# A change to a kernel

A Trainium2 kernel in Tile. Each change is traced through the code before it is run; then its result is given, and at the end why.

## The inputs

From the reference program:

~~~python
D_MODEL = 1024
BATCH = 1
SEQ = 256
DEPTH = 1
CHUNK = 64
HEAD_DIM = 64
N_BRANCH = 4
BRANCH_WIDTH = D_MODEL // N_BRANCH
CONV_WIDTH = 3
SC_WIDTH = BRANCH_WIDTH
SB_HEADS = BRANCH_WIDTH // HEAD_DIM
SB_WIDTH = SB_HEADS * HEAD_DIM
SB_BLOCK = 128
RW_HEADS = BRANCH_WIDTH // HEAD_DIM
RW_WIDTH = RW_HEADS * HEAD_DIM
RW_DECAY_LORA = 64
RW_A_LORA = 64
RW_GATE_LORA = 128
RW_GN_EPS = 64e-5
RW_DECAY_SCALE = math.exp(-0.5)
SG_GROUPS = 4
SG_WIDTH = BRANCH_WIDTH
SG_GROUP_WIDTH = SG_WIDTH // SG_GROUPS
SG_CHUNK = 128
D_FF = ((8 * D_MODEL // 3 + 127) // 128) * 128
RMS_EPS = 1e-6
LN_EPS = 1e-5
SC_OFF = 0
SB_OFF = SC_OFF + 3 * SC_WIDTH
RW_OFF = SB_OFF + 3 * SB_WIDTH
RW_COLS = 3 * RW_WIDTH + RW_DECAY_LORA + RW_A_LORA + RW_GATE_LORA
SG_OFF = RW_OFF + RW_COLS
GATE_OFF = SG_OFF + 2 * SG_WIDTH
IN_COLS = GATE_OFF + N_BRANCH * D_MODEL
N_META = 16
NORM_EPS = 1e-6
SSM_WIDTH = D_MODEL // 2
SSM_GROUP = 16
SSM_GROUPS = SSM_WIDTH // SSM_GROUP
SSM_STATE = 64
def setup_inputs(seed=0):
    out = dict(first_inputs(seed))
    for name, value in second_inputs(seed + 1).items():
        if name != "x":
            out[name + "_2"] = value
    return out
def setup_inputs(seed=0):
    import zlib
    import numpy as np
    out = dict(_drawn_inputs(seed))
    spreads = {}
    factors = {'rw_w2': 2.784,
     'rw_a0': 4.538,
     'rw_k_k': 29.028,
     'rw_k_a': 4.3,
     'rw_gn_g': 4.486,
     'rw_gn_b': 8.0,
     'sg_ln_g': 8.0,
     'sg_ln_b': 46.047,
     'sg_b': 4.116,
     'ssm_a_re_2': 64.0,
     'ssm_a_im_2': 41.152,
     'ssm_log_dt_2': 42.104,
     'ssm_b_re_2': 50.36,
     'ssm_b_im_2': 51.648,
     'ssm_c_re_2': 50.368,
     'ssm_c_im_2': 51.184,
     'ssm_w_glu_2': 9.986,
     'ssm_b_glu_2': 64.0,
     'ml_conv_b_2': 3.068,
     'ml_norm_g_2': 4.722,
     'norm2_g_2': 13.486,
     'final_norm_g_2': 7.885,
     'ml_skip_2': 3.424}
    for name, (base, spread) in spreads.items():
        noise = np.random.default_rng([zlib.crc32(name.encode()), seed]).standard_normal(out[name].shape)
        drawn = base * np.exp(spread * noise) if base else spread * noise
        out[name] = jnp.asarray(drawn.astype(out[name].dtype))
    for name, factor in factors.items():
        out[name] = (out[name] * factor).astype(out[name].dtype)
    return out
~~~

## The kernel

This version passes the check below. Parts that the changes do not touch are left out, as marked.

~~~python
import math
import numpy as np
import concourse.bass as bass
import concourse.tile as tile
from concourse import mybir
F32 = mybir.dt.float32
F32R = mybir.dt.float32r
U32 = mybir.dt.uint32
AF = mybir.ActivationFunctionType
ALU = mybir.AluOpType
AX = mybir.AxisListType
PSUM = bass.MemoryType.PSUM
P = 128
D = 1024
T1 = 256
NM = 16
T2 = T1 + NM
DFF = 2816
NFF = DFF // P
DECAY = math.exp(-0.5)
NE = 128
TOPK = 16
BIG = 1.0e30
NORM_EPS = 1e-6
RW_ORDER = (6, 2, 3, 0, 1, 4, 5, 7)
BR_ORDER = (0, 1, 3, 2)
RATE = 1.3
RATE2 = 2.0
DEBUG = False
def _tiles(w, nts, kts, order):
    k, n = w.shape
    t = w.reshape(k // P, P, n // P, P)[:, :, nts][kts]
    t = t.transpose(2, 0, 1, 3) if order == "nk" else t.transpose(0, 2, 1, 3)
    return t.reshape(-1, P, P)
def _segments():
    k8 = list(range(8))
    segs = [("rw", "w_in", [12 + n for n in RW_ORDER], k8, "nk")]
    segs.append(("sbqk", "w_in", [6, 7, 8, 9], k8, "nk"))
    segs.append(("sbv", "w_in", [10, 11], k8, "kn"))
    segs.append(("sgv", "w_in", [22, 23], k8, "kn"))
    segs.append(("sgu", "w_in", [20, 21], k8, "nk"))
    segs.append(("sc", "w_in", [2, 4, 0, 3, 5, 1], k8, "nk"))
    for b in BR_ORDER:
        m = ("sc_out", "sb_out", "rw_out", "sg_out")[b]
        pair = [(f"gate{b}", "w_in", [24 + b * 8 + n for n in k8], k8, "nk"), (f"br{b}", m, k8, [0, 1], "nk")]
        segs += pair[::-1] if b == BR_ORDER[-1] else pair
    segs.append(("wo", "w_o", k8, k8, "nk"))
    for i in range(NFF + 1):
        if i < NFF:
            segs.append((f"up{i}", "w_up", [i, NFF + i], k8, "nk"))
        if i:
            segs.append((f"dn{i - 1}", "w_down", k8, [i - 1], "kn"))
    w2 = "w_in_2"
    segs.append(("us", w2, [0, 1, 2, 3], k8, "nk"))
    segs.append(("xm", w2, [4 + n for n in k8], k8, "nk"))
    segs.append(("zm0", w2, [12, 13, 14, 15], k8, "kn"))
    segs.append(("zm1", w2, [16, 17, 18, 19], k8, "kn"))
    segs.append(("gs", w2, [20 + n for n in k8], k8, "nk"))
    segs.append(("gm", w2, [28 + n for n in k8], k8, "nk"))
    segs.append(("glu", "ssm_w_glu_2", [0, 1, 2, 3], [0, 1, 2, 3], "nk"))
    segs.append(("so", "w_ssm_out_2", k8, [0, 1, 2, 3], "nk"))
    segs.append(("mo", "w_ml_out_2", k8, k8, "nk"))
    segs.append(("w2", "w_out_2", k8, k8, "nk"))
    segs.append(("pq", "peer_w_q_2", list(range(16)), k8, "nk"))
    return segs
SEGS = _segments()
SEG_BASE = {}
_n = 0
for _s in SEGS:
    SEG_BASE[_s[0]] = _n
    _n += len(_s[2]) * len(_s[3])
N_TILES = _n
N_UNITS = N_TILES // 8
COLS = [
# ... lines 75 to 79 left out
COL = {}
# ... lines 81 to 84 left out
N_COLS = _c
ROWS = [("rw_w0", 256), ("rw_gn_g", 256), ("rw_gn_b", 256), ("sg_ln_g", 256), ("sg_ln_b", 256)]
ROW = {}
# ... lines 88 to 91 left out
N_ROWS = _c
# ... lines 93 to 95 left out
    same = (a // 64) == (b // 64)
# ... lines 97 to 116 left out
def _constants2():
    r = np.arange(P)
    sel = np.zeros((P, 4, P))
    for h in range(4):
        sel[h, h] = 1
    fsel = np.zeros((P, 4))
    fsel[4 + np.arange(4), np.arange(4)] = 1
    out = {"le": r[:, None] <= r[None, :], "le16": r[:, None] <= r[None, :] + NM, "sel": sel.reshape(P, -1), "fsel": fsel}
    return {k: np.asarray(v, np.float32) for k, v in out.items()}
# ... lines 126 to 132 left out
def _s5_layout(one):
    lam = np.stack([one("ssm_a_re_2"), one("ssm_a_im_2"), np.repeat(one("ssm_log_dt_2")[:, None], 64, 1)])
    lam = lam.reshape(3, 16, P).transpose(2, 0, 1).reshape(P, 48)
    bp, cp = np.zeros((P, 2, 16, 32), np.float32), np.zeros((P, 2, 16, 32), np.float32)
    for i, z in enumerate(("re", "im")):
        b, c = one(f"ssm_b_{z}_2"), one(f"ssm_c_{z}_2")
        for g in range(32):
            q, e = g // 2, g % 2
            bp[e * 64:(e + 1) * 64, i, q, e * 16:(e + 1) * 16] = b[g]
            cp[e * 64:(e + 1) * 64, i, q, e * 16:(e + 1) * 16] = c[g].T
    d = np.tile(one("ssm_d_2").reshape(16, 32).T, (4, 1))
    return np.concatenate([lam, bp.reshape(P, -1), cp.reshape(P, -1), d], 1)
def _ml_layout(one):
    def fm(w):
        return w.reshape(8, P, 4).transpose(1, 0, 2).reshape(P, 32)
# ... lines 148 to 157 left out
_CST = _constants()
CST = {}
# ... lines 160 to 163 left out
N_CST = _c
def _layout(x):
    f = {k: np.asarray(v) for k, v in x.items()}
    def one(name):
        a = f[name]
        return a if name.startswith("final_norm_g") else a[0]
    def fm(a):
        n, t = a.shape[1] // P, a.shape[0]
        return np.ascontiguousarray(a.T.reshape(n, P, t).transpose(1, 0, 2))
# ... lines 173 to 192 left out
    def __init__(self, t):
        self.t, self.at = t, 0
    def a(self, *shape):
        n = int(np.prod(shape))
        assert self.at + n <= 4096, self.at + n
        v = self.t[:, self.at:self.at + n]
        self.at += n
        if len(shape) == 2:
            v = v.rearrange("p (a b) -> p a b", a=shape[0])
        elif len(shape) == 3:
            v = v.rearrange("p (a b c) -> p a b c", a=shape[0], b=shape[1])
        return v
def _bc(ap, axis, n):
    v = ap.unsqueeze(axis)
    shape = list(v.shape)
    shape[axis] = n
    return v.to_broadcast(shape)
class _K:
    def __init__(self, ctx, tc, I):
        self.tc, self.nc, self.I = tc, tc.nc, I
        self.misc = ctx.enter_context(tc.tile_pool(name="misc", bufs=1))
        self.bigp = ctx.enter_context(tc.tile_pool(name="big", bufs=8))
        self.g8p = ctx.enter_context(tc.tile_pool(name="g8", bufs=3))
        self.wp = ctx.enter_context(tc.tile_pool(name="w", bufs=4))
        self.dram = ctx.enter_context(tc.tile_pool(name="dram", bufs=1, space=bass.MemoryType.DRAM))
        self.pl = ctx.enter_context(tc.tile_pool(name="pl", bufs=4, space=PSUM))
        self.pd = ctx.enter_context(tc.tile_pool(name="pd", bufs=2, space=PSUM))
        self.src = [I["W"][u] for u in range(N_UNITS)] + [I["U"][i] for i in range(NE)] + [I["V"][i] for i in range(NE)]
        self.raw, self.units, self.done = [], {}, 0
        self.at = -1
        self.bg, self.credit, self.rate = [], 0.0, RATE
        self.half = None
        self.n = 0
    def name(self, s):
        self.n += 1
        return f"{s}{self.n}"
    def big(self, s, dt=F32):
        return _Space(self.bigp.tile([P, 4096], dt, name=self.name(s), tag="big"))
    def g8(self, s, shape=(8, T2), dt=F32):
        return self.g8p.tile([P, *shape], dt, name=self.name(s), tag="g8")
    def ps(self, s):
        return self.pl.tile([P, 512], F32, name=self.name(s), tag="pl")
    def ps2(self, s):
        self.half = None
        return self.pd.tile([P, 1024], F32, name=self.name(s), tag="pd")
    def pm_(self, s):
        if self.half is None:
            t = self.ps2(s)
            self.half = t[:, 512:]
            return t[:, :512]
        t, self.half = self.half, None
        return t
    def load(self, end):
        while len(self.raw) < min(end, len(self.src)):
            raw = self.wp.tile([P, 8, P], F32, name=self.name("wr"), tag="wr", bufs=4)
            self.nc.sync.dma_start(raw, self.src[len(self.raw)])
            self.raw.append(raw)
    def enter(self, u):
        self.at = u
        for v in range(u + 1, u + 4):
            self.load(v)
            self.ahead(v)
        self.load(u + 7)
        self.units.pop(u - 2, None)
        self.tick()
    def ahead(self, end):
        nc = self.nc
        while self.done < min(end, len(self.raw)):
            raw = self.raw[self.done]
            hi = self.wp.tile([P, 8, P], F32R, name=self.name("wh"), tag="wh", bufs=4)
            nc.scalar.copy(hi, raw)
            lo = self.wp.tile([P, 8, P], F32R, name=self.name("wl"), tag="wl", bufs=4)
            nc.vector.tensor_tensor(lo, raw, hi.bitcast(F32), ALU.subtract)
            self.units[self.done] = hi, lo
            self.raw[self.done] = None
            self.done += 1
    def tick(self):
        self.credit = min(self.credit + self.rate, 2 * self.rate)
        for gen in list(self.bg):
            if self.credit <= 0:
                break
            c = next(gen, None)
            if c is None:
                self.bg.remove(gen)
                if DEBUG:
                    print("done", gen.__name__, "at unit", self.at)
            else:
                self.credit -= c
    def start(self, gen):
        self.bg.append(gen)
        return gen
    def finish(self, gen):
        if gen in self.bg:
            n = sum(1 for _ in gen)
            self.bg.remove(gen)
            if DEBUG:
                print("left", gen.__name__, n, "at unit", self.at)
    def stream(self, u):
        if u > self.at:
            self.enter(u)
        return self.units[u]
    def unit(self, i):
        u, j = divmod(i, 8)
        return self.stream(u) + (j,)
    def w(self, seg, i):
        hi, lo, j = self.unit(SEG_BASE[seg] + i)
        return hi[:, j], lo[:, j]
    def mm3(self, out, wh, wl, ah, al, first, last):
        mm = self.nc.tensor.matmul
        mm(out, wh, ah, start=first, stop=False)
        mm(out, wh, al, start=False, stop=False)
        mm(out, wl, ah, start=False, stop=last)
    def lin(self, seg, i0, kt, hi, lo, out):
        for k in range(kt):
            wh, wl = self.w(seg, i0 + k)
            self.mm3(out, wh, wl, hi(k), lo(k), k == 0, k == kt - 1)
    def lin_nat(self, seg, hi, lo, outs, tsl, n2=2, kt=8, i0=0):
        mm = self.nc.tensor.matmul
        for k in range(kt):
            b = SEG_BASE[seg] + i0 + k * n2
            wh, wl, j = self.unit(b)
            rh = wh[:, j:j + n2].rearrange("p a b -> p (a b)")
            rl = wl[:, j:j + n2].rearrange("p a b -> p (a b)")
            for o, s in zip(outs, tsl):
                mm(o, hi(k)[:, s], rh, start=k == 0, stop=False)
                mm(o, hi(k)[:, s], rl, start=False, stop=False)
                mm(o, lo(k)[:, s], rh, start=False, stop=k == kt - 1)
    def split(self, hi, lo, src):
        self.nc.scalar.copy(hi, src)
        self.nc.vector.tensor_tensor(lo, src, hi.bitcast(F32), ALU.subtract)
    def pre(self, hi, lo, x, g):
        self.nc.scalar.activation(hi, x, AF.Copy, scale=g)
        self.nc.vector.scalar_tensor_tensor(lo, x, g, hi.bitcast(F32), ALU.mult, ALU.subtract)
    def square(self, k, x):
        s = self.misc.tile([P, T2], F32, name=self.name("sq"), tag="hn" if k else "rs", bufs=2 if k else 1)[:, :T1]
        self.nc.scalar.activation(s, x, AF.Square)
        if k == 0:
            self.part = [s, None]
        elif k < 7:
            self.nc.gpsimd.tensor_tensor(self.part[0], self.part[0], s, ALU.add)
        else:
            self.part[1] = s
    def rstd(self):
        nc = self.nc
        ms = self.ps("ms")[:, :T1]
        for i, s in enumerate(self.part):
            nc.tensor.matmul(ms, self.ones, s, start=i == 0, stop=i == 1)
        rs = self.misc.tile([P, T2], F32, name=self.name("rs"), tag="rs")
        nc.scalar.activation(rs[:, :T1], ms, AF.Sqrt, bias=self.eps, scale=1.0 / D)
        nc.vector.reciprocal(rs[:, :T1], rs[:, :T1])
        return rs[:, :T1]
    def normed(self, x, g, rs, hi, lo, T):
        for k in range(8):
            h = self.misc.tile([P, T2], F32, name=self.name("hn"), tag="hn", bufs=2)[:, :T]
            self.nc.vector.scalar_tensor_tensor(h, x[:, k], self.cols[:, g + k:g + k + 1], rs, ALU.mult, ALU.mult)
            self.split(hi[:, k, :T], lo[:, k, :T], h)
            yield 0.8
def _prep(K, dump):
    nc, I, cols = K.nc, K.I, K.cols
    g = nc.gpsimd
    act, mm, tp = nc.scalar.activation, nc.tensor.matmul, nc.tensor.transpose
    tt, ts, stt = nc.vector.tensor_tensor, nc.vector.tensor_scalar, nc.vector.scalar_tensor_tensor
    EW, CX, TT, ZZ, BX = (K.big(f"s5{i}") for i in range(5))
# ... lines 356 to 369 left out
    def expand(w, e, dst):
        g.tensor_tensor(dst.rearrange("p (a b) -> p a b", b=4), _bc(w[:, 4 * e:4 * e + 4], 1, 32), _bc(msk, 2, 4), ALU.mult)
    K.s5 = ew, cx, tz, z2, tmp, pw, u4
    K.mlf = TT, M5, mp, nqk, wv, fold, ex, expand
# ... lines 374 to 376 left out
    B = raw[:, 48:1072].rearrange("p (a b c) -> p a b c", a=2, b=16)
    C = raw[:, 1072:2096].rearrange("p (a b c) -> p a b c", a=2, b=16)
# ... lines 379 to 384 left out
    for _ in range(4):
        yield 0.1
    v = [sc[:, i] for i in range(32)]
    dt, rho, th, n, r, sn, cs_, hs, den, kr, ki, u, w = v[:13]
    act(dt, ld, AF.Exp)
    tt(rho, lr, dt, ALU.mult)
    tt(th, li, dt, ALU.mult)
    act(rho, rho, AF.Exp)
    ts(n, th, 1.0 / (2 * math.pi), 12582912.0, ALU.mult, ALU.add)
# ... lines 394 to 402 left out
    act(hs, r, AF.Sin, scale=0.5)
# ... lines 404 to 419 left out
    tt(w, u, li, ALU.mult)
    tt(ki, ki, w, ALU.subtract)
    tt(kr, kr, den, ALU.mult)
    tt(ki, ki, den, ALU.mult)
    yield 0.4
    def cmul(dr, di, xr_, xi, yr, yi, a, b, f):
        f(a, xr_, yr, ALU.mult)
        f(b, xi, yi, ALU.mult)
        f(dr, a, b, ALU.subtract)
        f(a, xr_, yi, ALU.mult)
        f(b, xi, yr, ALU.mult)
        f(di, a, b, ALU.add)
# ... lines 432 to 454 left out
    for _ in range(18):
        yield 0.1
    for i in range(2):
        for q4 in range(4):
            pt = K.ps("pt")
            for j in range(4):
                mm(pt[:, j * P:(j + 1) * P], bx[i][:, 4 * q4 + j].rearrange("p a b -> p (a b)"), K.ident, start=True, stop=True)
            nc.scalar.copy(ew[:, 4 * q4:4 * q4 + 4, i], pt.rearrange("p (a b) -> p a b", a=4))
            yield 0.1
    pk = K.ps("pk")
# ... lines 465 to 492 left out
def _block2(K, X, eps, dump, stop):
    nc, I, cols = K.nc, K.I, K.cols
    g = nc.gpsimd
    act, mm, tp = nc.scalar.activation, nc.tensor.matmul, nc.tensor.transpose
    tt, ts, stt = nc.vector.tensor_tensor, nc.vector.tensor_scalar, nc.vector.scalar_tensor_tensor
    scopy, vcopy = nc.scalar.copy, nc.vector.tensor_copy
    xr = X[:, :, NM:]
    ew, cx, tz, z2, tmp, pw, u4 = K.s5
    y4 = tmp[:, 0:1024].rearrange("p (a b) -> p a b", a=16)
    TT, M5, mp, nqk, wv, fold, ex, expand = K.mlf
    def col(name, i=0):
        return cols[:, COL[name] + i:COL[name] + i + 1]
# ... lines 505 to 507 left out
    M1, M2 = (K.big(f"ml{i}") for i in range(2))
    xp, xc = M1.a(8, 275), M2.a(8, T2)
    us = M2.a(4, 4, 68)
    yv = M1.a(4, T1)
    vx = M5.a(3, 4, 257)
    hb = K.misc.tile([P, 4], F32, name="hbglu")
    ts(hb, cols[:, COL["ssm_b_glu_2"]:COL["ssm_b_glu_2"] + 4], 0.5, None, ALU.mult)
    nc.gpsimd.memset(xp[:, :, 0:3], 0.0)
    dg = K.misc.tile([P, 4, P], F32, name="dg", tag="ix")
# ... lines 517 to 532 left out
    def spread():
        pq = K.ps("pq")
        for j in (2, 3, 0, 1):
            mm(pq[:, j * P:(j + 1) * P], K.ones, dg[:, j], start=True, stop=True)
        scopy(qq[:, NM:], pq[:, 256:512])
        r2b = K.misc.tile([P, T2], F32, name="r2b", tag="rs")[:, :T1]
        scopy(r2b, pq[:, 0:256])
        return r2b
    def residual(r2b):
        for k in range(8):
            stt(xr[:, k], xr[:, k], col("final_norm_g", k), r2b, ALU.mult, ALU.mult)
            yield 0.4
    wait = []
    for n in range(4):
        p = K.ps("us")
        K.lin("us", n * 8, 8, hh, hl, p[:, :T2])
        wait.append((n, p))
        if n == 0:
# ... lines 551 to 553 left out
        if n >= 2:
            for n, p in wait:
                v = lambda z: z.rearrange("p (j t) -> p t j", t=4)
                tt(us[:, n], v(p[:, :T2]), v(qq), ALU.mult)
            wait = []
    def ssm():
        yield 0.1
        du = K.dram.tile([P, 1088], F32, name="du")
# ... lines 562 to 576 left out
        K.bg.sort(key=[ml_, sc, res].index)
        K.e_done = True
# ... lines 579 to 593 left out
        N = 68
        for i, d in enumerate(lv):
            m = len(range(2 * d - 1, N, 2 * d))
            if m:
                yield from step(i, slice(2 * d - 1, N, 2 * d), slice(d - 1, d - 1 + 2 * d * (m - 1) + 1, 2 * d))
        for i, d in reversed(list(enumerate(lv))):
            m = len(range(3 * d - 1, N, 2 * d))
            if m:
                yield from step(i, slice(3 * d - 1, N, 2 * d), slice(2 * d - 1, 2 * d - 1 + 2 * d * (m - 1) + 1, 2 * d))
        for h in range(2):
            p = K.pm_("py")
# ... lines 605 to 612 left out
        dy = K.dram.tile([P, 1024], F32, name="dy")
# ... lines 614 to 622 left out
        K.R1 = K.big("s5r", F32R)
        K.yh, K.yl = K.R1.a(4, T1), K.R1.a(4, T1)
        K.split(K.yh, K.yl, yv)
        yield 1.1
    def xm(n):
        p = K.ps("xm")
        K.lin("xm", n * 8, 8, hh, hl, p[:, :T2])
        tt(xp[:, n, 3:], p[:, :T2], qq, ALU.mult)
        act(xc[:, n], xp[:, n, 3:], AF.Identity, bias=col("ml_conv_b_2", n), scale=col("ml_conv_w_2", 24 + n))
        K.xm = n
    K.xm, K.e_done = -1, False
    KT_ = [(0, P, 0), (P, P, 1), (2 * P, NM, 2)]
    GR = K.misc.tile([P, 4 * T2], F32, name="GR", tag="ix")
    ssq = K.misc.tile([P, 16], F32, name="ssq")
    K.hz_done = False
    def memory():
        for n in range(8):
# ... lines 640 to 642 left out
            for j in range(3):
                stt(c, xp[:, n, j:j + T2], col("ml_conv_w_2", 8 * j + n), c, ALU.mult, ALU.add)
            yield 1.25
            if n % 4 == 3:
                act(xc[:, n - 3:n + 1], xc[:, n - 3:n + 1], AF.Silu)
        dump("xc", xc)
        while not K.e_done:
            yield 0.1
        for t0, w, i in KT_:
            g.memset(vx[:w, i, :, 256:257], 1.0)
        for e in range(8):
# ... lines 654 to 656 left out
            p = K.pm_("pk")
            mm(p[:, :T2], ex[:, e % 2], xc[:, e], start=True, stop=True)
            act(kT[:, e], p[:, :T2], AF.Copy, scale=1.0 / 16)
            p = K.pm_("pv")
            for t0, w, i in KT_:
                mm(p[:w, i * P:(i + 1) * P], xp[:, e, 3 + t0:3 + t0 + w], ex[:, 2], start=True, stop=True)
            o = (e % 2) * P
            scopy(vx[:, 0:2, e // 2, o:o + P], p[:, 0:2 * P].rearrange("p (a b) -> p a b", a=2))
            scopy(vx[:NM, 2, e // 2, o:o + P], p[:NM, 2 * P:3 * P])
        pg = K.pm_("pg")
        for e in range(8):
            mm(pg[:8, :T2], fold[:, 0, e], xc[:, e], start=e == 0, stop=False)
        for e in range(8):
            mm(pg[:8, :T2], fold[:, 1, e], xp[:, e, 3:], start=False, stop=e == 7)
        ga, gl, gB, gM = (GR[:, i * T2:(i + 1) * T2] for i in range(4))
        act(ga[:8], pg[:8, :T2], AF.Identity, bias=mp[:8, 480:481])
        act(gl[:8], ga[:8], AF.Abs)
        act(gl[:8], gl[:8], AF.Exp, scale=-1.0)
        act(gl[:8], gl[:8], AF.Ln, bias=1.0)
        stt(gl[:8], ga[:8], 0.0, gl[:8], ALU.min, ALU.subtract)
        yield 0.4
        pf = K.pm_("pf")
        mm(pf[:4, :T2], cs("fsel")[:8], gl[:8], start=True, stop=True)
        scopy(gB[:4], pf[:4, :T2])
        scan = nc.vector.tensor_tensor_scan
        one = K.ones[:4, 0:1].to_broadcast([4, T2])
        scan(gB[:4], one, gB[:4], 0.0, ALU.mult, ALU.add)
        tt(gl[:4], ga[:4], gB[:4], ALU.subtract)
        scan(gM[:4], one, gl[:4], 0.0, ALU.mult, ALU.max)
        tt(gB[:4], gB[:4], gM[:4], ALU.add)
        act(gB[:4], gB[:4], AF.Exp, scale=-1.0)
        gc = K.misc.tile([P, 20], F32, name="gcol")
        yield 0.4
        pt = K.pm_("pt")
        for t0, w, i in KT_:
            o = (0, 4, 16)[i]
            tp(pt[:w, o:o + 4], gl[:4, t0:t0 + w], K.ident[:4, :4])
        for t in range(2):
            tp(pt[:, 8 + t * 4:12 + t * 4], gB[:4, NM + t * P:NM + (t + 1) * P], K.ident[:4, :4])
        vcopy(gc[:, 0:16], pt[:, 0:16])
        vcopy(gc[:NM, 16:20], pt[:NM, 16:20])
        while not K.hz_done:
            yield 0.1
        act(hz, hz, AF.Copy, bias=0.5, scale=0.5)
        for e in range(8):
            act(xs[:, e], xc[:, e, NM:], AF.Copy, scale=col("ml_skip_2", e))
        K.R2 = K.big("mlr", F32R)
        K.oh, K.ol = oh, ol = K.R2.a(8, T1), K.R2.a(8, T1)
# ... lines 705 to 707 left out
        for h in range(4):
            pm = K.pm_("pM")
            mm(pm[:, :T1], cs("sel")[:4, h * P:(h + 1) * P], gM[:4, NM:], start=True, stop=True)
            for w, m, q in ((w0, pm[:, :T1], gc[:, h:h + 1]), (w1[:, a1:], pm[:, a1:T1], gc[:, 4 + h:5 + h]),
                            (w2[:, a1:], pm[:NM, a2:T1], gc[:NM, 16 + h:17 + h])):
                ts(w, m, q, 0.0, ALU.subtract, ALU.max)
                act(w, w, AF.Exp, scale=-1.0)
            yield 1.0
# ... lines 716 to 718 left out
            p0, p1 = K.pm_("pS"), K.pm_("pS")
            for o, s0, n, t0 in ((p0[:, :T1], 0, P, 0), (p1[:, 0:T1 - a1], P, P, a1), (p1[:NM, 256:256 + NM], 2 * P, NM, a2)):
                for c in range(2):
                    e = 2 * h + c
                    mm(o, kT[:, e, s0:s0 + n], xc[:, e, NM + t0:], start=c == 0, stop=c == 1)
            tt(w0, w0, p0[:, :T1], ALU.mult)
            tt(w1[:, a1:], w1[:, a1:], p1[:, 0:T1 - a1], ALU.mult)
            tt(w2[:, a1:], w2[:, a1:], p1[:NM, 256:256 + NM], ALU.mult)
            yield 1.2
            for t in range(2):
# ... lines 729 to 732 left out
                if t:
                    mm(o, w1[:, q], vx[:, 1, h], start=False, stop=False)
                    mm(o, w2, vx[:NM, 2, h], start=False, stop=True)
                else:
                    mm(o, w1[:NM, q], vx[:NM, 1, h], start=False, stop=True)
                i = t * 4 + h
# ... lines 739 to 751 left out
            for hh_ in (h - 1, h):
                for t in range(2):
                    z = hz[:, t, hh_ * 256:(hh_ + 1) * 256]
                    act(z, z, AF.Copy, scale=ssq[:, t * 4 + hh_:t * 4 + hh_ + 1])
            yield 0.1
            for e in range(2 * h - 2, 2 * h + 2):
                pt = K.pm_("pt")
                for t in range(2):
                    tp(pt[:, t * P:(t + 1) * P], hz[:, t, e * P:(e + 1) * P], K.ident)
                stt(xs[:, e], pt[:, :T1], col("ml_norm_g_2", e), xs[:, e], ALU.mult, ALU.add)
                K.split(oh[:, e], ol[:, e], xs[:, e])
                if e % 2:
                    yield 1.5
        dump("ml", xs)
    K.rate = RATE2
    sc, ml_, res = K.start(ssm()), K.start(memory()), K.start(residual(r2b))
    for n in range(8):
        xm(n)
    if DEBUG:
        print("xm ends", K.at)
    M4 = K.big("ml4")
    cst = M4.a(N_CST2)
    nc.scalar.dma_start(cst, I["cst2"])
    cs = lambda n: cst[:, CST2[n][0]:CST2[n][0] + CST2[n][1]]
    kT = M4.a(8, T2)
    ws = M4.a(640)
    M3 = K.big("ml3")
# ... lines 779 to 785 left out
    K.hz_done = True
    gs, gm = K.g8("gs", (8, T1)), None
    gm = [M.a(T1) for M, m in ((M1, 3), (M2, 3), (M4, 1), (TT, 1)) for _ in range(m)]
    for nm, dst in (("gs", [gs[:, n] for n in range(8)]), ("gm", gm)):
        for n in range(8):
            p = K.ps("g")
            K.lin(nm, n * 8, 8, hr, hlr, p[:, :T1])
            tt(dst[n], p[:, :T1], qq[:, NM:], ALU.mult)
            act(dst[n], dst[n], AF.Tanh, scale=0.5)
    K.finish(sc)
    th = us.rearrange("p n t j -> p (n t j)")[:, :1024].rearrange("p (n t) -> p n t", n=4)
    y2h, y2l = K.R1.a(4, T1), K.R1.a(4, T1)
    for n in range(4):
        p = K.ps("gl")
        K.lin("glu", n * 4, 4, lambda k: K.yh[:, k], lambda k: K.yl[:, k], p[:, :T1])
        z = th[:, n]
        act(z, p[:, :T1], AF.Tanh, bias=hb[:, n:n + 1], scale=0.5)
        act(z, z, AF.Copy, bias=0.5, scale=0.5)
        tt(z, z, yv[:, n], ALU.mult)
        K.split(y2h[:, n], y2l[:, n], z)
    dump("s5", th)
    for n in range(8):
        p = K.ps("so")
        K.lin("so", n * 4, 4, lambda k: y2h[:, k], lambda k: y2l[:, k], p[:, :T1])
        z = gs[:, n].rearrange("p (j t) -> p j t", t=4)
        stt(z, z, 1.0, p[:, :T1].rearrange("p (t j) -> p j t", t=4), ALU.add, ALU.mult)
    K.finish(ml_)
    mh, ml = K.g8("mh", (8, T1), F32R), K.g8("ml", (8, T1), F32R)
    for n in range(8):
        p = K.ps("mo")
        K.lin("mo", n * 8, 8, lambda k: K.oh[:, k], lambda k: K.ol[:, k], p[:, :T1])
        stt(gm[n], gm[n], 1.0, p[:, :T1], ALU.add, ALU.mult)
        tt(gs[:, n], gs[:, n], gm[n], ALU.add)
        K.split(mh[:, n], ml[:, n], gs[:, n])
    K.finish(res)
    K.rate = RATE
    hi0, lo0 = K.big("h0", F32R).a(8, T1), K.g8("lo0", dt=F32R)
    for n in range(8):
        p = K.ps("w2")
        K.lin("w2", n * 8, 8, lambda k: mh[:, k], lambda k: ml[:, k], p[:, :T1])
        stt(xr[:, n], p[:, :T1], 0.5, xr[:, n], ALU.mult, ALU.add)
        K.pre(hi0[:, n], lo0[:, n, :T1], xr[:, n], col("norm2_g_2", n))
        K.square(n, xr[:, n])
    dump("x4", xr)
    K.between = hi0, lo0
CREDIT = 1.45
def _peer(K, X, eps, O, dump, stop):
    nc, I = K.nc, K.I
    g = nc.gpsimd
    act, mm, tp = nc.scalar.activation, nc.tensor.matmul, nc.tensor.transpose
    tt, ts, stt = nc.vector.tensor_tensor, nc.vector.tensor_scalar, nc.vector.scalar_tensor_tensor
    scopy, vcopy = nc.scalar.copy, nc.vector.tensor_copy
    xr = X[:, :, NM:]
    hi0, lo0 = K.between
    h0, l0 = (lambda k: hi0[:, k]), (lambda k: lo0[:, k, :T1])
    hi1, lo1 = K.g8("hh", dt=F32R), K.g8("hl", dt=F32R)
    hh, hl = (lambda k: hi1[:, k, :T1]), (lambda k: lo1[:, k, :T1])
    TA, TB, TC = K.big("tka"), K.big("tkb"), K.big("tkc")
    sc = TA.a(2, 16, P)
    qT = TB.a(16, T1)
    keys = TC.a(16, P)
    nc.scalar.dma_start(keys, I["keysT"])
    ix = K.misc.tile([P, 4 * T2], F32, name="ix", tag="ix")
    iT, jT, gT = (ix[:, i * T1:(i + 1) * T1] for i in range(3))
    slots = {}
    def slot(i):
        if i // 16 not in slots:
            slots[i // 16] = K.big("act").a(16, T1)
        return slots[i // 16]
    def top16(val, idx, src, tmp):
        nc.vector.max(val[:, 0:8], src)
        nc.vector.max_index(idx[:, 0:8], val[:, 0:8], src)
        nc.vector.match_replace(tmp, val[:, 0:8], src, -3.0e38)
        nc.vector.max(val[:, 8:16], tmp)
        nc.vector.max_index(idx[:, 8:16], val[:, 8:16], tmp)
    sv2, si2 = [TC.a(16, 16) for _ in range(2)], [TC.a(16, 16) for _ in range(2)]
    sf = TA.t[:, 0:256].rearrange("p (a b) -> p a b", a=16)
    cv, ci, fa, fb, fi, fj, tmp = (TC.a(P) for _ in range(7))
    sm = TC.a(16)
    def first(t, m):
        top16(sv2[t][:, m], si2[t][:, m].bitcast(U32), sc[:, t, m], tmp)
    def second(t):
        cand = TB.t[:, 0:2048].rearrange("p (h a b) -> p h a b", h=8, a=16)
        eq = TB.t[:, 2048:4096]
        tmp2 = eq[:, 0:256]
        sv, si = sv2[t], si2[t]
        vcopy(sf, si.bitcast(U32))
        v2 = sv.rearrange("p (h e) a -> p h e a", e=2)
        f2 = sf.rearrange("p (h e) a -> p h e a", e=2)
        for h in range(8):
            g.tensor_tensor(cand[:, h], _bc(v2[:, h, 0], 2, 16), _bc(v2[:, h, 1], 1, 16), ALU.add)
        yield 0.3
        cv8 = cv.rearrange("p (h k) -> p h k", h=8)
        ci8 = ci.rearrange("p (h k) -> p h k", h=8)
        for h in range(8):
            top16(cv8[:, h], ci8[:, h].bitcast(U32), cand[:, h].rearrange("p a b -> p (a b)"), tmp2)
            yield 1.8
        tt(fi.rearrange("p (h k) -> p h k", h=8), cv8, _bc(cv8[:, :, 0], 2, 16), ALU.subtract)
        act(fi, fi, AF.Exp)
        f8 = fi.rearrange("p (h k) -> p h k", h=8)
        nc.vector.tensor_reduce(sm[:, 0:8], f8, AX.X, ALU.add)
        nc.vector.reciprocal(sm[:, 0:8], sm[:, 0:8])
        tt(f8, f8, _bc(sm[:, 0:8], 2, 16), ALU.mult)
        yield 0.6
        pt = K.ps("pt")
        tp(pt[:, 0:P], fi, K.ident)
        vcopy(fb, ci.bitcast(U32))
        ts(fa, fb, 1.0 / 16, -0.46875, ALU.mult, ALU.add)
        ts(fa, fa, 12582912.0, -12582912.0, ALU.add, ALU.add)
        stt(fb, fa, -16.0, fb, ALU.mult, ALU.add)
        yield 2.0
        for e, (f, o) in enumerate(((fa, fi), (fb, fj))):
            e3 = eq.rearrange("p (s a) -> p s a", a=16)
            tt(e3, _bc(f, 2, 16), _bc(K.iota[:, 0:16], 1, P), ALU.is_equal)
            for h in range(8):
                eh = e3[:, h * 16:(h + 1) * 16]
                g.tensor_tensor(eh, eh, _bc(f2[:, h, e], 1, 16), ALU.mult)
            nc.vector.tensor_reduce(o, e3, AX.X, ALU.add)
            yield 4.5
        for e, o in enumerate((fi, fj)):
            tp(pt[:, (e + 1) * P:(e + 2) * P], o, K.ident)
        q = slice(t * P, (t + 1) * P)
        for a, d in enumerate((gT, iT, jT)):
            vcopy(d[:, q], pt[:, a * P:(a + 1) * P])
        yield 0.8
    count = [0, 0]
    def onehot(q):
        t0 = 4 * q
        tt(ring[:, :, 2], _bc(K.iota, 1, 4), _bc(iT[:, t0:t0 + 4], 2, P), ALU.is_equal)
        for e in range(4):
            g.tensor_scalar(ring[:, e, 0], K.iota, jT[:, t0 + e:t0 + e + 1], None, ALU.is_equal)
            act(ring[:, e, 1], ring[:, e, 2], AF.Copy, scale=gT[:, t0 + e:t0 + e + 1])
    def gates():
        onehot(0)
        yield 1.5
        for q in range(64):
            if q % 2 == 0:
                pg = K.ps2("pG")
            for e in range(4):
                o = pg[:, (q % 2 * 4 + e) * P:(q % 2 * 4 + e + 1) * P]
                mm(o, ring[:, e, 0], ring[:, e, 1], start=True, stop=True)
            if q < 63:
                onehot(q + 1)
            if q % 2:
                n = count[1]
                v = pg.rearrange("p (t i) -> p i t", t=8)
                for s in range(8):
                    a, b = 16 * s, 16 * s + 16
                    m = min(max(n, a), b)
                    d = slot(a)[:, :, 4 * q - 4:4 * q + 4]
                    if m > a:
                        tt(d[:, :m - a], d[:, :m - a], v[:, a:m], ALU.mult)
                    if m < b:
                        scopy(d[:, m - a:], v[:, m:b])
                count[0] = 4 * (q + 1)
            yield 1.4
    wait = []
    for n in range(16):
        p = K.ps("q")
        raw = n < 6
        if n == 6:
            K.finish(nrm)
            ring = K.g8("ring", (4, 3, P))
        K.lin("pq", n * 8, 8, h0 if raw else hh, l0 if raw else hl, p[:, :T1])
        wait.append((n, p[:, :T1]))
        if n == 1:
            rs = K.rstd()
            nrm = K.start(K.normed(xr, COL["norm2_g_2"], rs, hi1, lo1, T1))
        if n == 0:
            continue
        for m, p in wait:
            if m < 6:
                tt(qT[:, m], p, rs, ALU.mult)
            else:
                scopy(qT[:, m], p)
        wait = []
        if n % 4 == 3:
            for t in range(2):
                p = K.ps("s")
                for j in range(4):
                    m = n - 3 + j
                    mm(p[:, j * P:(j + 1) * P], qT[:, m, t * P:(t + 1) * P], keys[:, m], start=True, stop=True)
                scopy(sc[:, t, n - 3:n + 1], p.rearrange("p (a b) -> p a b", a=4))
        if n >= 4:
            first(n % 2, (n - 4) // 2)
    def background():
        for m in range(6, 16):
            for t in range(2):
                first(t, m)
                yield 1.25
        for t in range(2):
            yield from second(t)
        yield from gates()
    bg = background()
    credit = 0.0
    for i in range(NE):
        uh, ul = K.stream(N_UNITS + i)
        p = K.ps("U")
        for k in range(8):
            K.mm3(p[:, :T1], uh[:, k], ul[:, k], hh(k), hl(k), k == 0, k == 7)
        d = slot(i)[:, i % 16]
        n = count[0]
        if n:
            a = K.misc.tile([P, T2], F32, name=K.name("ga"), tag="rs")
            act(a[:, :n], p[:, :n], AF.Gelu_apprx_tanh)
            tt(d[:, :n], d[:, :n], a[:, :n], ALU.mult)
        if n < T1:
            act(d[:, n:], p[:, n:T1], AF.Gelu_apprx_tanh)
        count[1] = i + 1
        credit += CREDIT
        while credit > 0:
            c = next(bg, None)
            if c is None:
                credit = -1e9
            else:
                credit -= c
                if DEBUG:
                    print("tile", i, "step", c, "tokens", count[0])
    for _ in bg:
        pass
    acc = [[K.pm_("acc") for _ in range(2)] for _ in range(2)]
    for t in range(2):
        for k in range(8):
            o = acc[t][k // 4][:, (k % 4) * P:(k % 4 + 1) * P]
            mm(o, xr[:, k, t * P:(t + 1) * P], K.ident, start=k % 4 == 0, stop=False, skip_group_check=True)
    wr = K.g8("wring", (4, 2, T1), F32R)
    fg, out = K.g8("fing", (D,)), K.g8("out", (2, D))
    nc.scalar.dma_start(fg, I["fing"].to_broadcast([P, D]))
    ss = K.misc.tile([P, 8], F32, name="ss")
    ts(ss[:, 7:8], slot(NE - 1)[:, 15, 0:1], 0.0, NORM_EPS * NORM_EPS, ALU.mult, ALU.add)
    act(ss[:, 7:8], ss[:, 7:8], AF.Sqrt)
    def weigh(i):
        K.split(wr[:, i % 4, 0], wr[:, i % 4, 1], slot(i)[:, i % 16])
    def gather(i, t):
        vh, vl = K.stream(N_UNITS + NE + i)
        q = slice(t * P, (t + 1) * P)
        for w, vs in ((wr[:, i % 4, 0], (vh, vl)), (wr[:, i % 4, 1], (vh,))):
            for c in range(2):
                for j, v in enumerate(vs):
                    mm(acc[t][c], w[:, q], v[:, 4 * c:4 * c + 4].rearrange("p a b -> p (a b)"), start=False,
                       stop=i == NE - 1 and len(vs) == 1, skip_group_check=True)
    for i in range(2):
        weigh(i)
    for i in range(NE):
        if i + 2 < NE:
            weigh(i + 2)
        gather(i, 0)
        if i < NE - 2:
            gather(i, 1)
    for i in (NE - 2, NE - 1):
        gather(i, 1)
    for t in range(2):
        st = ss[:, 4 * t:4 * t + 4]
        for c in range(2):
            q = slice(c * 512, (c + 1) * 512)
# ... lines 1041 to 1044 left out
        nc.vector.reciprocal(st[:, 2:3], st[:, 2:3])
        act(out[:, t, 0:512], out[:, t, 0:512], AF.Copy, scale=st[:, 2:3])
        nc.sync.dma_start(O["out"][t * P:(t + 1) * P, 0:512], out[:, t, 0:512])
        ts(out[:, t, 512:], out[:, t, 512:], st[:, 2:3], None, ALU.mult)
        nc.scalar.dma_start(O["out"][t * P:(t + 1) * P, 512:], out[:, t, 512:])
def trainium_kernel(ctx, tc, I, O, dump=None, stop=None):
    nc = tc.nc
    K = _K(ctx, tc, I)
    dump = dump or (lambda n, a: None)
    act, stt, tt, ts = nc.scalar.activation, nc.vector.scalar_tensor_tensor, nc.vector.tensor_tensor, nc.vector.tensor_scalar
    mm, tp = nc.tensor.matmul, nc.tensor.transpose
    vcopy, scopy = nc.vector.tensor_copy, nc.scalar.copy
    X = K.misc.tile([P, 8, T2], F32, name="X")
    xr = X[:, :, NM:]
    eye2 = K.misc.tile([P, 3 * P], F32, name="eye2")
# ... lines 1060 to 1063 left out
    nc.sync.dma_start(eye2, I["eye"])
    ident, K.ones, K.iota = eye2[:, :P], eye2[:, P:2 * P], eye2[:, 2 * P:]
    K.ident = ident
    K.cols = cols = K.misc.tile([P, N_COLS], F32, name="cols")
    nc.scalar.dma_start(cols, I["cols"])
    eps = K.misc.tile([P, 2], F32, name="eps")
    nc.vector.memset(eps[:, 0:1], 1e-6)
    nc.vector.memset(eps[:, 1:2], 64e-5)
    meta = K.misc.tile([P, 8, NM], F32, name="meta")
    g2 = K.misc.tile([P, 8, 2], F32, name="g2")
    nc.gpsimd.memset(g2, 1.0)
    K.eps = eps[:, 0:1]
    def col(name, i=0):
        return cols[:, COL[name] + i:COL[name] + i + 1]
# ... lines 1078 to 1088 left out
    h0, l0 = (lambda k: hi0[:, k]), (lambda k: lo0[:, k])
    hi1, lo1 = K.g8("hh", dt=F32R), K.g8("hl", dt=F32R)
    hh, hl = (lambda k: hi1[:, k, :T1]), (lambda k: lo1[:, k, :T1])
    A, B1, B2, B3 = K.big("wsA"), K.big("wsB"), K.big("wsC"), K.big("wsD")
    cst = A.a(N_CST)
    nc.scalar.dma_start(cst, I["cst"])
    def cs(name):
        o, w = CST[name]
        return cst[:, o:o + w]
    rows = A.a(N_ROWS)
    nc.scalar.dma_start(rows, I["rows"].to_broadcast([P, N_ROWS]))
    def row(name, p=P):
        w = dict(ROWS)[name]
        return rows[:p, ROW[name]:ROW[name] + w]
    small = A.a(1024)
    nc.scalar.dma_start(small, I["small"])
    YF = K.big("ysplit", F32R)
# ... lines 1106 to 1108 left out
    nc.scalar.dma_start(sgb[0:1], I["sgb"])
    zz = K.g8("zz")
    nc.gpsimd.memset(zz[:, :, 0:1], 0.0)
    zp = B1.a(8, T1)
    omu = B1.a(8)
    ts(omu, cols[:, COL["rw_mu"]:COL["rw_mu"] + 8], -1.0, 1.0, ALU.mult, ALU.add)
    def shift(n, p):
        tt(zz[:, n, 1:T1 + 1], p, rs, ALU.mult)
        act(zp[:, n], zz[:, n, 1:T1 + 1], AF.Copy, scale=omu[:, n:n + 1])
        stt(zp[:, n], zz[:, n, 0:T1], col("rw_mu", n), zp[:, n], ALU.mult, ALU.add)
    wait = []
    for j, n in enumerate(RW_ORDER):
        p = K.ps("z")
        K.lin("rw", j * 8, 8, h0, l0, p[:, :T1])
        wait.append((n, p[:, :T1]))
        if j == 1:
            rs = K.rstd()
            nrm = K.start(K.normed(xr, COL["mix_norm_g"], rs, hi1, lo1, T1))
        if j:
            for w in wait:
# ... lines 1129 to 1131 left out
    def rwkv():
# ... lines 1133 to 1141 left out
        act(sg, pL, AF.Tanh, scale=0.5)
        act(sg, sg, AF.Copy, bias=0.5, scale=0.5)
        ha0 = B1.a(2)
        ts(ha0, cols[:, COL["rw_a0"]:COL["rw_a0"] + 2], 0.5, None, ALU.mult)
        ra = B2.a(2, T1)
        pa = K.pm_("pa")
        for c in range(2):
            mm(pa[:, c * T1:(c + 1) * T1], small[64:, c * P:(c + 1) * P], zp[64:, 6], start=True, stop=True)
            act(ra[:, c], pa[:, c * T1:(c + 1) * T1], AF.Tanh, bias=ha0[:, c:c + 1], scale=0.5)
        act(ra, ra, AF.Copy, bias=0.5, scale=0.5)
        gg = B1.a(2, 256)
        act(txw, zp[:, 7], AF.Tanh, scale=0.5)
        act(txw, txw, AF.Copy, bias=0.5, scale=0.5)
        kk, tmp = B2.a(2, T1), B2.a(2, T1)
        for c in range(2):
# ... lines 1157 to 1205 left out
        AB = [B3.a(4, 128) for _ in range(2)]
        AK = [B3.a(4, 128) for _ in range(2)]
# ... lines 1208 to 1236 left out
        for src, dst in ((zv, vn), (bt, bn), (kt, kn)):
            yield 0.3
            pt = K.pm_("pt")
            for c in range(2):
                for t in range(2):
                    tp(pt[:, t * 256 + c * P:t * 256 + (c + 1) * P], src[:, c, t * P:(t + 1) * P], ident)
            scopy(dst.rearrange("p a b -> p (a b)"), pt)
        pb = K.pm_("pb")
        for t in range(2):
# ... lines 1246 to 1278 left out
        S, SP = B1.a(2, 128), B1.a(2, 64)
# ... lines 1280 to 1282 left out
        for ch in range(4):
            yield 0.9
            t, cp = ch // 2, (ch % 2) * 64
            q = slice(cp, cp + 64)
            ix = lambda h: (h % 2, t * 2 + h // 2)
            pr = K.pm_("pr")
            for c in range(2):
                if ch:
                    mm(pr[q, c * 128:c * 128 + 128], ar[:, c, ch, 0:64], S[:, c], start=True, stop=False)
                for h in (2 * c, 2 * c + 1):
                    p, i = ix(h)
                    mm(pr[q, hs(h)], AK[p][q, i, 0:64], vn[q, t, hs(h)], start=ch == 0, stop=ch == 0 or h % 2 == 1)
            scopy(Rr[q, t], pr[q, :256])
            yield 0.1
            pu = K.pm_("pu")
            for h in range(4):
                p, i = ix(h)
                mm(pu[q, hs(h)], Zm[q, p * 4 + i], Rr[q, t, hs(h)], start=True, stop=True)
            scopy(Uu[q, t], pu[q, :256])
# ... lines 1302 to 1310 left out
            for c in range(2):
                if ch:
                    mm(py[q, c * 128:c * 128 + 128], ar[:, c, ch, 64:128], S[:, c], start=True, stop=False)
                for h in (2 * c, 2 * c + 1):
                    p, i = ix(h)
                    mm(py[q, hs(h)], AK[p][q, i, 64:128], vn[q, t, hs(h)], start=ch == 0, stop=False)
                    mm(py[q, hs(h)], AB[p][q, i, 64:128], Uu[q, t, hs(h)], start=False, stop=ch == 0 or h % 2 == 1)
            if ch < 3:
                for h in range(4):
# ... lines 1320 to 1323 left out
                    if ch:
                        ts(SP[z, c], sd, pc, None, ALU.mult)
                        stt(sd, psn[z, c * 64:c * 64 + 64], pc, SP[z, c], ALU.mult, ALU.add)
                    else:
                        ts(sd, psn[z, c * 64:c * 64 + 64], pc, None, ALU.mult)
            scopy(yn.rearrange("p (t h) c -> p t (h c)", t=2)[q, t], py[q, :256])
# ... lines 1330 to 1333 left out
        ts(st[:, 0:8], st[:, 0:8], 1.0 / 64, None, ALU.mult)
        tt(yn, yn, _bc(st[:, 0:8], 2, 64), ALU.subtract)
        yield 1.3
        tt(sq, yn, yn, ALU.mult)
# ... lines 1338 to 1350 left out
        yield 1.2
        pt = K.pm_("pyt")
        for c in range(2):
            for t in range(2):
                tp(pt[:, c * T1 + t * P:c * T1 + (t + 1) * P], yf[:, t, c * P:(c + 1) * P], ident)
        K.split(yh[:, 4:6], yl[:, 4:6], pt.rearrange("p (a b) -> p a b", a=2))
        dump("y_c", (yh, yl, 4))
    rw = K.start(rwkv())
# ... lines 1359 to 1361 left out
    for n in range(4):
        p = K.ps("q")
        K.lin("sbqk", n * 8, 8, h0, l0, p[:, :T1])
        stt(qk[:, n], p[:, :T1], 0.125 if n < 2 else 1.0, rs, ALU.mult, ALU.mult)
    K.finish(nrm)
    po = [K.ps("v"), K.ps("v")]
# ... lines 1368 to 1370 left out
    def stick():
# ... lines 1372 to 1394 left out
        for h in range(4):
# ... lines 1396 to 1398 left out
            mm(pc[:, P:256], K.ones, sp[:, h, 256:384], start=False, stop=True)
            tt(zm[:, h], zm[:, h], pc[:, :384], ALU.subtract)
            act(zm[:, h], zm[:, h], AF.Exp)
        yield 0.5
# ... lines 1403 to 1422 left out
    def spatial():
        st = C.a(2, 8)
        for t in range(2):
# ... lines 1426 to 1429 left out
            nc.vector.reciprocal(st[:, t, 7:8], st[:, t, 7:8])
            ts(gv[:, t], gv[:, t], st[:, t, 6:7], st[:, t, 7:8], ALU.subtract, ALU.mult)
            yield 1.2
        tt(gv, gv, _bc(row("sg_ln_g"), 1, 2), ALU.mult)
# ... lines 1434 to 1465 left out
    hgb = K.misc.tile([P, 32], F32, name="hgb")
    ts(hgb, cols[:, COL["gate_b"]:COL["gate_b"] + 32], 0.5, None, ALU.mult)
    chains = {1: sb, 2: rw, 3: sgc}
    def gate(b, n, g):
        p = K.ps("g")
        K.lin(f"gate{b}", n * 8, 8, hh, hl, p[:, :T1])
        act(g, p[:, :T1], AF.Tanh, bias=hgb[:, b * 8 + n:b * 8 + n + 1], scale=0.5)
    def branch(b, n, o):
        K.lin(f"br{b}", n * 2, 2, lambda k: yh[:, 2 * b + k], lambda k: yl[:, 2 * b + k], o)
# ... lines 1475 to 1500 left out
    F = K.big("ffn")
    FR = K.big("ffnr", F32R)
# ... lines 1503 to 1542 left out
    def down(i, done=None):
        a, b = uh[i % 4]
        for n in range(8):
            wh, wl = K.w(f"dn{i}", n)
            o = acc[n // 2][:, (n % 2) * T1:(n % 2 + 1) * T1]
            mm(o, wh, a, start=i == 0 and n % 2 == 0, stop=False, skip_group_check=True)
            mm(o, wh, b, start=False, stop=False, skip_group_check=True)
            mm(o, wl, a, start=False, stop=i == NFF - 1 and n % 2 == 1, skip_group_check=True)
            if done and n % 2:
                done(n // 2)
# ... lines 1553 to 1558 left out
    hmeta = K.misc.tile([P, 8, NM], F32, name="hmeta")
    gg = K.misc.tile([P, 8], F32, name="gg")
    qq = K.misc.tile([P, T2], F32, name="qq")
    rr = K.misc.tile([P, 16], F32, name="rr")
# ... lines 1563 to 1567 left out
    msum = K.misc.tile([P, NM], F32, name="msum")
# ... lines 1569 to 1576 left out
    def residual(m):
        q = slice(2 * m, 2 * m + 2)
        tt(xr[:, q], acc[m].rearrange("p (a b) -> p a b", a=2), xr[:, q], ALU.add)
        for n in (2 * m, 2 * m + 1):
            K.pre(hi0[:, n, NM:], lo0[:, n, NM:], xr[:, n], gg[:, n:n + 1])
        act(sq[:, q], xr[:, q], AF.Square)
    down(NFF - 1, residual)
    dump("x2", xr)
    K.between = sq, g2, rr, qq, hi0, lo0
# ... lines 1586 to 1589 left out
def kernel(**inputs):
# ... lines 1591 to 1595 left out
    I = {k[3:]: nc.dram_tensor(k, v.shape, mybir.dt.from_np(v.dtype), kind="ExternalInput").ap() for k, v in arrays.items()}
    O = {"out": nc.dram_tensor("out_0", (T1, D), F32, kind="ExternalOutput").ap()}
# ... lines 1598 to 1603 left out
~~~

## The check

Each version is built for the chip and then run in the instruction-level simulator with its race detector on. The run must end, and the outputs must be finite and agree with the reference within bounds. A version can fail by a data race, a semaphore race, a deadlock, NaN or inf, wrong values, a read of memory that it has not written, or a refusal by the build. The simulator fills memory that was never written with NaN and refuses most reads of bytes that still belong to an earlier tile. Tile gives a tile its slot at its first write; tiles of one tag take their slots in the order in which the code first writes them, while other ready work may be reordered; a deadlock over slots is found when the kernel is built.

## Change 1, to the kernel above

~~~diff
--- before.py
+++ after.py
@@ -5,6 +5,7 @@
 from concourse import mybir
 F32 = mybir.dt.float32
 F32R = mybir.dt.float32r
+F16 = mybir.dt.float16
 U32 = mybir.dt.uint32
 AF = mybir.ActivationFunctionType
 ALU = mybir.AluOpType
@@ -26,7 +27,7 @@
 BR_ORDER = (0, 1, 3, 2)
 RATE = 1.3
 RATE2 = 2.0
-DEBUG = False
+DEBUG = True
 def _tiles(w, nts, kts, order):
     k, n = w.shape
     t = w.reshape(k // P, P, n // P, P)[:, :, nts][kts]
@@ -828,7 +829,9 @@
         K.square(n, xr[:, n])
     dump("x4", xr)
     K.between = hi0, lo0
-CREDIT = 1.45
+CREDIT, CREDIT0 = 1.3, 2.2
+ACT_TOKENS = 2
+GP = 4
 def _peer(K, X, eps, O, dump, stop):
     nc, I = K.nc, K.I
     g = nc.gpsimd
@@ -846,7 +849,7 @@
     keys = TC.a(16, P)
     nc.scalar.dma_start(keys, I["keysT"])
     ix = K.misc.tile([P, 4 * T2], F32, name="ix", tag="ix")
-    iT, jT, gT = (ix[:, i * T1:(i + 1) * T1] for i in range(3))
+    iT, jT, gh, gl = (ix[:, i * T1:(i + 1) * T1] for i in range(4))
     slots = {}
     def slot(i):
         if i // 16 not in slots:
@@ -905,27 +908,39 @@
         for e, o in enumerate((fi, fj)):
             tp(pt[:, (e + 1) * P:(e + 2) * P], o, K.ident)
         q = slice(t * P, (t + 1) * P)
-        for a, d in enumerate((gT, iT, jT)):
+        for a, d in ((1, iT), (2, jT)):
             vcopy(d[:, q], pt[:, a * P:(a + 1) * P])
+        ts(half, pt[:, 0:P], 16384.0, None, ALU.mult)
+        vcopy(gh[:, q], half)
+        stt(gl[:, q], pt[:, 0:P], 16384.0, gh[:, q], ALU.mult, ALU.subtract)
         yield 0.8
     count = [0, 0]
     def onehot(q):
-        t0 = 4 * q
-        tt(ring[:, :, 2], _bc(K.iota, 1, 4), _bc(iT[:, t0:t0 + 4], 2, P), ALU.is_equal)
         for e in range(4):
-            g.tensor_scalar(ring[:, e, 0], K.iota, jT[:, t0 + e:t0 + e + 1], None, ALU.is_equal)
-            act(ring[:, e, 1], ring[:, e, 2], AF.Copy, scale=gT[:, t0 + e:t0 + e + 1])
-    def gates():
-        onehot(0)
-        yield 1.5
-        for q in range(64):
+            c = 4 * q + e
+            i_, j_, h_, l_ = (z[:, c:c + 1] for z in (iT, jT, gh, gl))
+            r = ring[:, q % 2, e]
+            g.tensor_scalar(r[:, 0], iota, j_, 1.0 / 16384, ALU.is_equal, ALU.mult)
+            if e < ACT_TOKENS:
+                ts(r[:, 2], iota, i_, None, ALU.is_equal)
+                act(r[:, 1], r[:, 2], AF.Copy, scale=h_)
+                act(r[:, 2], r[:, 2], AF.Copy, scale=l_)
+            else:
+                ts(r[:, 1], iota, i_, h_, ALU.is_equal, ALU.mult)
+                ts(r[:, 2], iota, i_, l_, ALU.is_equal, ALU.mult)
+    def gates(t):
+        for q in range(32 * t, 32 * t + 2):
+            onehot(q)
+            yield 0.5
+        for q in range(32 * t, 32 * t + 32):
             if q % 2 == 0:
                 pg = K.ps2("pG")
             for e in range(4):
                 o = pg[:, (q % 2 * 4 + e) * P:(q % 2 * 4 + e + 1) * P]
-                mm(o, ring[:, e, 0], ring[:, e, 1], start=True, stop=True)
-            if q < 63:
-                onehot(q + 1)
+                for w in (1, 2):
+                    mm(o, ring[:, q % 2, e, 0], ring[:, q % 2, e, w], start=w == 1, stop=w == 2)
+            if q % 32 < 30:
+                onehot(q + 2)
             if q % 2:
                 n = count[1]
                 v = pg.rearrange("p (t i) -> p i t", t=8)
@@ -945,7 +960,10 @@
         raw = n < 6
         if n == 6:
             K.finish(nrm)
-            ring = K.g8("ring", (4, 3, P))
+            ring8 = K.g8("ring").rearrange("p a b -> p (a b)")
+            ring = ring8[:, :1536].bitcast(F16).rearrange("p (s e w k) -> p s e w k", s=2, e=4, w=3)
+            iota, half = (ring8[:, 1536 + 64 * i:1600 + 64 * i].bitcast(F16) for i in range(2))
+            vcopy(iota, K.iota)
         K.lin("pq", n * 8, 8, h0 if raw else hh, l0 if raw else hl, p[:, :T1])
         wait.append((n, p[:, :T1]))
         if n == 1:
@@ -968,14 +986,15 @@
                 scopy(sc[:, t, n - 3:n + 1], p.rearrange("p (a b) -> p a b", a=4))
         if n >= 4:
             first(n % 2, (n - 4) // 2)
+    def select(t):
+        for m in range(6, 16):
+            first(t, m)
+            yield 1.25
+        yield from second(t)
     def background():
-        for m in range(6, 16):
+        for f in (select, gates):
             for t in range(2):
-                first(t, m)
-                yield 1.25
-        for t in range(2):
-            yield from second(t)
-        yield from gates()
+                yield from f(t)
     bg = background()
     credit = 0.0
     for i in range(NE):
@@ -986,13 +1005,13 @@
         d = slot(i)[:, i % 16]
         n = count[0]
         if n:
-            a = K.misc.tile([P, T2], F32, name=K.name("ga"), tag="rs")
+            a = K.misc.tile([P, T2], F32, name=K.name("ga"), tag="hn", bufs=2)
             act(a[:, :n], p[:, :n], AF.Gelu_apprx_tanh)
-            tt(d[:, :n], d[:, :n], a[:, :n], ALU.mult)
+            (g.tensor_tensor if i % GP else tt)(d[:, :n], d[:, :n], a[:, :n], ALU.mult)
         if n < T1:
             act(d[:, n:], p[:, n:T1], AF.Gelu_apprx_tanh)
         count[1] = i + 1
-        credit += CREDIT
+        credit += CREDIT if count[0] else CREDIT0
         while credit > 0:
             c = next(bg, None)
             if c is None:
~~~

### Trace

1. The diff, hunk by hunk.
 - `F16` is added, and `DEBUG = True` turns on the build-time prints.
 - `CREDIT` 1.45 becomes 1.3, with `CREDIT0` 2.2 while `count[0]` is 0. `ACT_TOKENS` and `GP` are new.
 - The `ix` tile is cut in four: `iT, jT, gh, gl`.
 - `second` now writes `half`, `gh` and `gl` in place of `gT`.
 - `onehot(q)` writes a two-slot fp16 ring with three rows per token. `gates(t)` runs per half, with two matmuls per token into `pG`.
 - `ring8` is a full `g8` tile whose first write is `vcopy(iota, K.iota)` at n == 6.
 - `background` becomes select(0), select(1), gates(0), gates(1).
 - `ga` moves from tag `rs` to tag `hn` (bufs=2), and three of four multiplies move to GpSimd.

2. `DEBUG`. The prints use `gen.__name__`, `self.at`, `n`, `c` and `count[0]`. Generators carry `__name__`, and the other names are bound at those points. No instruction is emitted.

3. Bytes of `ix`. The tile is 4 * 272 = 1088 floats. Four pieces of 256 end at 1024. `gh` and `gl` columns 0..127 are written in `second(0)` and 128..255 in `second(1)`. Every `onehot` comes after both, since `select` precedes `gates`.

4. Layout of `ring8`. `g8` gives 8 * 272 = 2176 floats. `[:, :1536]` in fp16 is 3072 elements, and 2*4*3*128 = 3072. `iota` takes floats 1536..1599 and `half` 1600..1663, each 128 fp16 values. The regions are disjoint and all start on 4-byte boundaries. The tag's largest tile already has this size, so no space is added. `half` and `iota` are closure names bound at n == 6, long before `background` first runs.

5. Can the earlier first write of `ring8` block? The `g8` tag has three slots, and `hh` and `hl` hold two. The third belonged to `lo0`, read through `l0` only where `raw`, so n = 0..5. The write is placed after the matmuls of n = 5 and before those of n = 6. `K.finish(nrm)` stands before it and, of the `g8` tiles, touches only `hi1` and `lo1`. The slot therefore frees on earlier work alone. At the end, `wring`, `fing` and `out` follow after `hh`, `hl` and `ring8` have their last uses.

6. Does the new select order spoil data? `sf` is `TA.t[:, 0:256]`, which is `sc[:, 0, 0:2]`. `select(0)` now runs `second(0)` before `first(1, m)` for m = 6..15. Those read `sc[:, 1, m]`, at float 2048 + 128m and above, outside 0..255. Scores for t = 0, m = 0 and 1, were consumed by `first` at n = 4 and n = 6. `cand` and `eq` overwrite `qT` in TB, whose last read is the score matmuls at n = 15. `sv2[t]` and `si2[t]` are separate per t. `tmp` is shared, but each use writes it before reading. Nothing needed is lost.

7. Slots of tag `big` (8). TA, TB and TC are held, so five `act` tiles fit, for i < 80. Does select end before i = 80? Per t: 10 * 1.25 + 0.3 + 8 * 1.8 + 0.6 + 2.0 + 9.0 + 0.8 = 39.6, so 79.2 in all. At 2.2 per tile that is 36 tiles, where 1.45 took about 55. The first `gates` store then writes all eight `act` tiles after the last access of TA, TB and TC. Gates cost 2 * (1.0 + 44.8) = 91.6, about 70 tiles at 1.3, ending near i = 106. The trailing `for _ in bg` covers any remainder.

8. PSUM tile `pt` in `second` stays live across yields of 2.0, 4.5 and 4.5. At 2.2 credit per tile that spans about five `U` tiles, against more than seven at 1.45. The hold is shorter in tile order, and the other three `pl` slots still serve `U`. `pd` use is one `pG` per two values of q, as before.

9. Ring trips. gates(0): onehot(0) fills slot 0 and onehot(1) slot 1. At q = 0 the matmuls read slot 0, then onehot(2) rewrites slot 0, placed after them, so Tile draws the WAR edge. At q = 29, `29 < 30` issues onehot(31). q = 30 and 31 issue none. gates(1) starts with onehot(32) and (33), slots 0 and 1, and its last fill is onehot(63) at q = 61. Each fill is read exactly once.

10. Accumulation in `pG`. For each e the hi matmul has start and the lo matmul adds on the same 128 columns. The Trainium skill's PSUM page says a start clears the bits of the whole bank but not the data. The next e's start therefore leaves finished columns intact, and no group is open when it comes. q even uses bank 0, q odd bank 1.

11. Numbers. Gates are at most 1, so `half` is at most 16384, inside fp16 range. 1/16384 = 2^-14 is the smallest normal fp16 value, exact. `gh` is the value read back from `half`, so multiplying it by the one-hot gives it exactly. `gl` is the remainder, at most 4 near the top, and rounding it to 11 bits leaves about 2^-22 relative. Very small gates fall into subnormals, with a loss below 2^-28 even if those were flushed. Within a head, each (i, j) pair is distinct per token. PSUM receives h * 2^-14 + l * 2^-14 in fp32. Integers 0..127 are exact in fp16, so `is_equal` still matches.

12. Operand legality. Both matmul operands are fp16 with 128 partitions, output fp32. `ts(half, pt...)` and the `stt` each have one PSUM tensor input and an SBUF output. The pointer scalars `i_, h_` are both fp32. The GpSimd instructions touch only SBUF. A pointer plus an immediate already appears in `ts(w, m, q, 0.0, ...)`. No reduction writes fp16. The in-place `act(r[:, 2], r[:, 2], ...)` is written after the act that reads the same row, so Tile draws the WAR edge; in itself it is element against same element. `ring8` starts fully overwritten wherever it is read: rows 0, 1, 2 are written for all e in both branches (e < 2 and e >= 2).

13. `ga` under tag `hn`. Earlier `hn` users are `square` (k >= 1) and `normed`. `self.part[1]` is last read in `rstd` at n = 1, and `normed` is exhausted by `K.finish(nrm)`. The new tile writes `[:n]` and reads `[:n]`. GpSimd reads `a` and `d`, then writes `d`. A later `tt` on `d[:, :m - a]` covers only columns 4q-4 onward, and `weigh` reads all of `d`. These are ordinary tracked dependencies on one tile. The GpSimd multiply stays in each partition, so the cores' lack of a mutual barrier has no effect.

14. Coverage of tokens. `count[0]` steps 8, 16, ..., 128, 136, ..., 256. For tile i, columns below `count[0]` hold stored gates multiplied by `a`; those above hold the gelu, multiplied later with `m = count[1]`. The gates(t) split leaves `count` untouched between halves, so each product happens once.

15. Weighing. No printed line gives a fault. The riskiest new access is the size-changing view of `ring8` together with its earlier first write. It closes on 3072 = 2*4*3*128 and on `raw = n < 6`, which ends the reads of `lo0`. The second risk is `sf` over `sc`, closed by the offset of `sc[:, 1]`. A small risk remains in how the builder takes the fp16 view of an fp32 tile. The forecast is a pass.

Verdict before the run: it passes the check (chance of passing: 88 in 100).

### Result

The version passed the check.

## Why change 1 passed

A near version deadlocked:

~~~text
DeadlockException: Deadlock detected!
Tile fing1682_15402 (needed by I-15404, InstDMACopy from kernel.py::1041) is waiting for a slot of tag 'g8' of pool 'g8' (bufs=3); all of that tag's slots are held by hh941_8338, hl942_8339, ring983_8598.
Tile act1164_10264 (needed by I-10265, InstTensorCopy from kernel.py::954) is waiting for a slot of tag 'big' of pool 'big' (bufs=8); all of that tag's slots are held by act1033_9036, act1098_9638, act1161_10258, act1162_10260, act1163_10262, tka943_8340, tkb944_8341, tkc945_8342.
[cut]
~~~

From that version to this one:

~~~diff
--- before.py
+++ after.py
@@ -830,5 +830,5 @@
     dump("x4", xr)
     K.between = hi0, lo0
-CREDIT = 1.45
+CREDIT, CREDIT0 = 1.3, 2.2
 ACT_TOKENS = 2
 GP = 4
@@ -992,20 +992,11 @@
             yield 1.25
         yield from second(t)
-    late = select(1)
     def background():
-        yield from select(0)
-        for c in gates(0):
-            yield c
-            c = next(late, None)
-            if c is not None:
-                yield c
-        yield from late
-        yield from gates(1)
+        for f in (select, gates):
+            for t in range(2):
+                yield from f(t)
     bg = background()
     credit = 0.0
     for i in range(NE):
-        if i == 79:
-            for _ in late:
-                pass
         uh, ul = K.stream(N_UNITS + i)
         p = K.ps("U")
@@ -1021,5 +1012,5 @@
             act(d[:, n:], p[:, n:T1], AF.Gelu_apprx_tanh)
         count[1] = i + 1
-        credit += CREDIT
+        credit += CREDIT if count[0] else CREDIT0
         while credit > 0:
             c = next(bg, None)
~~~

The easiest place to break is tag `big`, which has 8 slots. `tka`, `tkb` and `tkc` hold three until the last `select` access, so only five `act` tiles fit. The first store in `gates` runs `for s in range(8)` and calls `slot(a)` for each, so it first writes every missing `act` tile at once. The sixth can get its slot only after TA, TB or TC has had its last access.

This version writes `for f in (select, gates)`. Both halves of `select` therefore come before any `gates` store, and every TA, TB and TC access precedes that sixth tile. `select` costs 79.2 credit, about 36 tiles at 2.2, so the U loop does not ask for the sixth tile at i = 80 before that either.

The near version interleaved `late = select(1)` with `gates(0)`. Its message shows `act1164_10264` waiting while five `act` tiles and `tka943`, `tkb944`, `tkc945` hold all eight slots. The consecutive names `act1161` to `act1164` fit one store. The rest of `select(1)`, written later, still needed TA, TB and TC. Its drain at `if i == 79` guarded only the U loop. The `fing` wait on `g8` is likely a consequence, since `ring983` still awaited its later gate work. The slot rule comes from the check's text; the holders come from the message.

The trace in hindsight. Step 7 decided it: "The first `gates` store then writes all eight `act` tiles after the last access of TA, TB and TC." Recounted, 39.6 per half, 79.2 in all, 36 tiles at 2.2 and 91.6 for gates hold. Step 15 misranked the risk by calling the `ring8` view "The riskiest new access"; the near run, which failed on the sixth `act` tile's first write, points to that write instead. The pass settles the doubt in step 15 about the fp16 view of an fp32 tile, for the build and the simulator only. The run does not show whether subnormals are flushed, so step 11's case remains open and was not run on a chip. Step 13's list of earlier `hn` users covers the printed lines only.

To carry over. When background work is reordered around a store that first writes several tiles of a tag, count the tag's slots and, to be safe, check that for each tile that exceeds them the last access of one more holder is written before it. A drain tied to a loop index does not guard a store inside the generator that is written before that index is reached.
